# A change to a kernel

A Trainium2 kernel in Tile. Each change is traced through the code before it is run; then its result is given, and at the end why.

## The inputs

From the reference program:

~~~python
D_MODEL = 1024
BATCH = 1
SEQ = 256
DEPTH = 2
HEAD_DIM = 64
N_HEADS_MOBA = 6
N_HEADS_MLA = 4
N_HEADS_FOX = 6
MOBA_BLOCK = 256
MOBA_TOPK = 3
MOBA_Q_BLOCK = 32
Q_BLOCK = 128
MLA_Q_RANK = 256
MLA_KV_RANK = 128
MLA_NOPE_DIM = 64
MLA_ROPE_DIM = 32
MLA_V_DIM = 64
MLA_QK_DIM = MLA_NOPE_DIM + MLA_ROPE_DIM
ROPE_THETA = 10000.0
T5_BUCKETS = 32
T5_MAX_DIST = 1024
D_FF = 2816
CONV_WIDTH = 3
NORM_EPS = 1e-6
NEG_INF = -1e30
W_MOBA = N_HEADS_MOBA * HEAD_DIM
W_MLA = N_HEADS_MLA * MLA_V_DIM
W_FOX = N_HEADS_FOX * HEAD_DIM
MIX_WIDTH = W_MOBA + W_MLA + W_FOX
PROJ_SIZES = (W_MOBA, W_MOBA, W_MOBA, MLA_Q_RANK, MLA_KV_RANK, MLA_ROPE_DIM, W_FOX, W_FOX, W_FOX, N_HEADS_FOX)
PROJ_COLS = sum(PROJ_SIZES)
kernel_name = "hymba_moba_mla_fox_convffn"
_drawn_inputs = setup_inputs
def setup_inputs(seed: int = 0) -> dict:
    key = jax.random.key(seed)
    ks = jax.random.split(key, 20)
    f32 = jnp.float32
    def nrm(k, shape, fan_in):
        return jax.random.normal(k, shape, f32) * (fan_in ** -0.5)
    def gain(k, shape):
        return 1.0 + 0.1 * jax.random.normal(k, shape, f32)
    L = DEPTH
    return {
        "x": jax.random.normal(ks[0], (BATCH, SEQ, D_MODEL), f32),
        "rel_bias": 0.5 * jax.random.normal(ks[1], (T5_BUCKETS, N_HEADS_MOBA), f32),
        "ln_mix_pre": gain(ks[2], (L, D_MODEL)),
        "ln_mix_post": gain(ks[3], (L, D_MODEL)),
        "ln_ffn_pre": gain(ks[4], (L, D_MODEL)),
        "ln_ffn_post": gain(ks[5], (L, D_MODEL)),
        "w_in": nrm(ks[6], (L, D_MODEL, PROJ_COLS), D_MODEL),
        "b_f": 2.0 + 0.5 * jax.random.normal(ks[7], (L, N_HEADS_FOX), f32),
        "q_norm": gain(ks[8], (L, MLA_Q_RANK)),
        "kv_norm": gain(ks[9], (L, MLA_KV_RANK)),
        "w_uq": nrm(ks[10], (L, MLA_Q_RANK, N_HEADS_MLA * MLA_QK_DIM), MLA_Q_RANK),
        "w_ukv": nrm(ks[11], (L, MLA_KV_RANK, N_HEADS_MLA * (MLA_NOPE_DIM + MLA_V_DIM)), MLA_KV_RANK),
        "w_o": nrm(ks[12], (L, MIX_WIDTH, D_MODEL), MIX_WIDTH),
        "w_up": nrm(ks[13], (L, D_MODEL, 2 * D_FF), D_MODEL),
        "conv_w": nrm(ks[14], (L, CONV_WIDTH, 2 * D_FF), CONV_WIDTH),
        "conv_b": 0.01 * jax.random.normal(ks[15], (L, 2 * D_FF), f32),
        "w_down": nrm(ks[16], (L, D_FF, D_MODEL), D_FF),
    }
def setup_inputs(seed=0):
    import zlib
    import numpy as np
    out = dict(_drawn_inputs(seed))
    spreads = {}
    factors = {'conv_b': 4.448}
    for name, (base, spread) in spreads.items():
        noise = np.random.default_rng([zlib.crc32(name.encode()), seed]).standard_normal(out[name].shape)
        drawn = base * np.exp(spread * noise) if base else spread * noise
        out[name] = __import__('jax').numpy.asarray(drawn.astype(out[name].dtype))
    for name, factor in factors.items():
        out[name] = (out[name] * factor).astype(out[name].dtype)
    return out
~~~

## The kernel

This version passes the check below.

~~~python
import math
from contextlib import ExitStack
import numpy as np
import concourse.bass as bass
import concourse.tile as tile
from concourse import mybir
from concourse._compat import with_exitstack
F32 = mybir.dt.float32
F32R = mybir.dt.float32r
AF = mybir.ActivationFunctionType
ALU = mybir.AluOpType
AX = mybir.AxisListType
D = 1024
S = 256
L = 2
HA, HB, HC = 6, 4, 6
PCOLS = 2726
FF = 2816
NJ = FF // 128
EXP_SET, GELU_SET = "natural_log_exp_and_others", "gelu_apprx_tanh_and_others"
NI = NJ // 2
AHEAD = 6
WBUFS = 8
RBUFS = 5
SKEW = 4
EPS = 1e-6
NEG = -1e30
QK = 96
C_U, C_M, C_R = 0, 128, 384
C_W = C_R + 2 * 96
def _consts():
    d = np.zeros((128, 256 + C_W), np.float32)
    c = d[:, 256:]
    p = np.arange(128)
    d[p, p] = 1.0
    c[:, C_U:C_U + 128] = (p[:, None] <= p[None, :])
    d[p, 128 + 127 - p] = 1.0
    j = np.arange(256)
    c[:, C_M:C_M + 256] = np.where(j[None, :] <= p[:, None] + 128, 0.0, NEG)
    inv = (np.float32(10000.0) ** (-np.arange(16, dtype=np.float32) / np.float32(16))).astype(np.float32)
    ang = np.arange(S, dtype=np.float32)[:, None] * inv[None, :]
    cos, sin = np.cos(ang).astype(np.float32), np.sin(ang).astype(np.float32)
    s = np.float32(QK ** -0.5)
    for t in range(2):
        r = slice(t * 128, (t + 1) * 128)
        tab = np.concatenate([cos[r], cos[r], sin[r], cos[r] * s, cos[r] * s, sin[r] * s], axis=1)
        c[:, C_R + t * 96:C_R + (t + 1) * 96] = tab
    n = np.arange(S)
    large = 16 + (np.log(np.maximum(n, 1).astype(np.float32) / np.float32(16))
                  / np.float32(math.log(64)) * np.float32(16)).astype(np.int32)
    bucket = np.where(n < 16, n, np.minimum(large, 31))
    oh = np.zeros((32, 256), np.float32)
    oh[bucket[255 - n], n] = 1.0
    return d, oh
@with_exitstack
def kernel_body(ctx: ExitStack, tc: tile.TileContext, x, rel_bias, ln_mix_pre, ln_mix_post,
                             ln_ffn_pre, ln_ffn_post, w_in, b_f, q_norm, kv_norm, w_uq, w_ukv, w_o,
                             w_up, conv_w, conv_b, w_down, cst_d, oh_d, out):
    nc = tc.nc
    pool = lambda n, b, **k: ctx.enter_context(tc.tile_pool(name=n, bufs=b, **k))
    const = pool("const", 1)
    raw = pool("raw", RBUFS)
    wpool = pool("wpool", WBUFS)
    xtp = pool("xtp", 2)
    q4 = pool("q4", 7)
    lay = pool("lay", 1)
    work = pool("work", 2)
    small = pool("small", 4)
    wk_p = pool("wkp", 8, space=bass.MemoryType.PSUM)
    drm = pool("drm", 1, space=bass.MemoryType.DRAM)
    def wk():
        return wk_p.tile([128, 512], F32, name="wk")
    def acc():
        return [wk(), wk()]
    def t2(shape, dt=F32):
        return work.tile(shape, dt, name="t2", bufs=4)
    def bcast(ap, n):
        return bass.AP(tensor=ap.tensor, offset=ap.offset, ap=[[0, 128], [1, n]])
    def feat_pair():
        xx = xtp.tile([128, 8, 2, S], F32R, name="xx")
        return xx[:, :, 0, :], xx[:, :, 1, :]
    def both(ah, k):
        a = ah[:, k, :]
        p = [list(v) for v in a.ap]
        p[-1][1] = 2 * S
        return bass.AP(tensor=a.tensor, offset=a.offset, ap=p)
    def tok(t):
        return slice(t * 128, t * 128 + 128)
    xt = [const.tile([128, D], F32, name=f"x{t}") for t in range(2)]
    x_v = x.rearrange("b (t p) d -> (b t) p d", p=128)
    cst = const.tile([128, C_W], F32, name="cst")
    ident = const.tile([128, 128], F32, name="ident")
    def gain(ap):
        g = lay.tile([128, D], F32, name="gain", bufs=2)
        nc.sync.dma_start(g, bcast(ap, D))
        return g
    ctx.enter_context(tc.manual_schedule())
    g0 = work.tile([128, D], F32, name="g0", tag="scr", bufs=2)
    nc.gpsimd.memset(g0, 0.0)
    oh = work.tile([32, 256 + HA], F32, name="oh", tag="pr", bufs=4)
    for c in (slice(0, 512), slice(512, 1024)):
        nc.sync.dma_start(xt[0][:, c], x_v[0][:, c])
    nc.scalar.dma_start(ident, cst_d[:, 0:128])
    nc.scalar.dma_start(g0[0:1, :], ln_mix_pre[0:1])
    ones = work.tile([128, 128], F32, name="ones", tag="pr", bufs=4)
    nc.vector.memset(ones, 0.0)
    nc.vector.memset(ones[0:1, :], 1.0)
    warm = t2([128, 512])
    nc.vector.memset(warm, 0.0)
    mhalf = const.tile([128, 1], F32, name="mhalf")
    nc.vector.memset(mhalf, -0.5)
    epsb = const.tile([128, 1], F32, name="epsb")
    nc.vector.memset(epsb, EPS)
    umat = cst[:, C_U:C_U + 128]
    onec = const.tile([128, 1], F32, name="onec")
    nc.vector.memset(onec, 1.0)
    onem = onec.to_broadcast([128, 128])
    mask = cst[:, C_M:C_M + 256]
    wps = wk()
    nc.tensor.matmul(wps, ones, warm, start=True, stop=True)
    gps0 = acc()
    for i in range(2):
        nc.tensor.matmul(gps0[i], ones, g0[:, 512 * i:512 * i + 512], start=True, stop=True)
    def plan():
        for l in range(L):
            wi = w_in[l].rearrange("(k p) c -> p k c", p=128)
            def nat_slabs(nm, c0, n):
                for h in range(4):
                    yield (l, nm, h), (wi[:, 2 * h:2 * h + 2, c0:c0 + n], (2, n))
            def qk_slabs(nm, c0):
                for i in range(6):
                    k = 4 * (i % 2)
                    yield (l, nm, i), (wi[:, k:k + 4, c0 + 256 * (i // 2):c0 + 256 * (i // 2) + 256], (4, 256))
            yield from nat_slabs("c", 1152, 416)
            yield from nat_slabs("v", 768, 384)
            qa_ = list(qk_slabs("qa", 0))
            yield from qa_[:2]
            yield (l, "uq", 0), (w_uq[l].rearrange("(k p) c -> p k c", p=128), (2, 384))
            yield (l, "uk", 0), (w_ukv[l], (512,))
            yield from qa_[2:]
            yield from nat_slabs("f", 2336, 390)
            yield from qk_slabs("qc", 1568)
            wo = w_o[l].rearrange("(k p) c -> k p c", p=128)
            for i in range(8):
                yield (l, "o", i), (wo[i], (1024,))
            wu = w_up[l].rearrange("(k p) c -> p k c", p=128)
            wd = w_down[l].rearrange("(k p) c -> k p c", p=128)
            for i in range(NI + 1):
                if i < 2:
                    for h in range(4):
                        yield (l, "gu", 4 * i + h), ([wu[:, 2 * h:2 * h + 2, c0 + 256 * i:c0 + 256 * i + 256]
                                                      for c0 in (0, FF)], (2, 2, 256))
                elif i < NI:
                    for nm, c0 in (("g", 0), ("u", FF)):
                        for h in range(2):
                            yield (l, nm, 2 * i + h), (wu[:, 4 * h:4 * h + 4, c0 + 256 * i:c0 + 256 * i + 256],
                                                       (4, 256))
                if i:
                    for a in range(2):
                        yield (l, "d", 2 * i - 2 + a), (wd[2 * i - 2 + a], (1024,))
    slabs = list(plan())
    index = {k: i for i, (k, _) in enumerate(slabs)}
    loaded = {}
    nxt = [0]
    staged = []
    nxd = [0]
    done = [0]
    left = [{"d": 4}.get(k[1], 2) for k, _ in slabs]
    hold = [False]
    def shaped(t, shp):
        v = t[:, :int(np.prod(shp))]
        if len(shp) == 3:
            return v.rearrange("p (a g b) -> p a g b", g=shp[1], b=shp[2])
        return v if len(shp) == 1 else v.rearrange("p (a b) -> p a b", b=shp[-1])
    def fetch(upto=10 ** 6, eng=None):
        while nxd[0] < min(nxt[0] + RBUFS, len(slabs), upto):
            _, (src, shp) = slabs[nxd[0]]
            nxd[0] += 1
            st = raw.tile([128, 1024], F32, name="st")
            if len(shp) == 3:
                for g in range(2):
                    nc.sync.dma_start(shaped(st, shp)[:, :, g, :], src[g])
            else:
                (eng or nc.sync).dma_start(shaped(st, shp), src)
            staged.append(st)
    lows = []
    def hi_next():
        key, (_, shp) = slabs[nxt[0]]
        nxt[0] += 1
        n = int(np.prod(shp))
        st = staged.pop(0)
        h = wpool.tile([128, 1024], F32R, name="wh")
        lo = wpool.tile([128, 1024], F32R, name="wl")
        nc.scalar.activation(h[:, :n], st[:, :n], AF.Copy)
        lows.append((h, lo, st, n))
        loaded[key] = (shaped(h, shp), shaped(lo, shp))
    def lo_next():
        if lows:
            h, lo, st, n = lows.pop(0)
            nc.vector.tensor_tensor(lo[:, :n], st[:, :n], h[:, :n].bitcast(F32), op=ALU.subtract)
    def split_next():
        hi_next()
        lo_next()
    def split_last():
        hi_next()
        lo_next()
    def convert(upto):
        fetch()
        while lows:
            lo_next()
        while nxt[0] <= min(upto, len(slabs) - 1) and nxt[0] - done[0] < WBUFS:
            split_next()
            fetch()
    def slab(key):
        i = index[key]
        convert(i if hold[0] else i + AHEAD)
        assert key in loaded, key
        left[i] -= 1
        done[0] += left[i] == 0
        return loaded[key]
    def mm3(o, stat, mov, start, stop):
        nc.tensor.matmul(o, stat[0], mov[0], start=start, stop=False)
        nc.tensor.matmul(o, stat[0], mov[1], start=False, stop=False)
        nc.tensor.matmul(o, stat[1], mov[0], start=False, stop=stop)
    def mm3s(o, pairs, start, stop):
        n = len(pairs)
        for i, (stat, mov) in enumerate(pairs):
            nc.tensor.matmul(o, stat[0], mov[0], start=start and i == 0, stop=False)
            nc.tensor.matmul(o, stat[0], mov[1], start=False, stop=False)
        for i, (stat, mov) in enumerate(pairs):
            nc.tensor.matmul(o, stat[1], mov[0], start=False, stop=stop and i == n - 1)
    def split(src, dh, dl):
        nc.scalar.activation(dh, src, AF.Copy)
        nc.vector.tensor_tensor(dl, src, dh.bitcast(F32), op=ALU.subtract)
    def rstd(ms):
        r = small.tile([128, 1], F32, name="r")
        nc.gpsimd.tensor_tensor(r, ms, epsb, op=ALU.add)
        nc.gpsimd.tensor_tensor(r, r, mhalf, op=ALU.pow)
        return r
    HALF = (slice(0, 512), slice(512, 1024))
    def rstd2(src, then=None):
        junk = work.tile([128, 512], mybir.dt.bfloat16, name="junk", bufs=1)
        ms = small.tile([128, 2], F32, name="ms")
        r = small.tile([128, 2], F32, name="r")
        for i in range(2):
            nc.scalar.activation(junk, src[i], AF.Square, scale=1.0 / 32, accum_out=ms[:, i:i + 1])
            if i == 0 and then is not None:
                then()
        def fin():
            nc.gpsimd.tensor_tensor(r[:, 0:1], ms[:, 0:1], epsb, op=ALU.add)
            nc.gpsimd.tensor_tensor(r[:, 1:2], r[:, 0:1], ms[:, 1:2], op=ALU.add)
            nc.gpsimd.tensor_tensor(r[:, 0:1], r[:, 1:2], mhalf, op=ALU.pow)
            return r[:, 0:1]
        return fin
    def scr():
        return work.tile([128, D], F32, name="scr", bufs=2)
    def prenorm(t, g, then=None, mid=None):
        fin = rstd2([xt[t][:, c] for c in HALF], then)
        if mid is not None:
            mid()
        r = fin()
        hn = scr()
        for i in range(2):
            nc.vector.scalar_tensor_tensor(hn[:, HALF[i]], xt[t][:, HALF[i]], r, g[i], op0=ALU.mult, op1=ALU.mult)
        return hn
    def to_feat(t, hn, xh, xl):
        for q in range(2):
            ps = wk().rearrange("p (c f) -> p c f", c=4)
            for c in range(4):
                nc.tensor.transpose(ps[:, c, :], hn[:, (4 * q + c) * 128:(4 * q + c + 1) * 128], ident)
            s = (slice(None), slice(4 * q, 4 * q + 4), tok(t))
            split(ps, xh[s], xl[s])
    def postnorm(t, a, g, dst=None, mid=None):
        fin = rstd2(a)
        y = scr()
        for i in (0, 1):
            nc.vector.tensor_tensor(y[:, HALF[i]], a[i], g[:, HALF[i]], op=ALU.mult)
        if mid is not None:
            mid()
        r = fin()
        for c in HALF:
            nc.vector.scalar_tensor_tensor(xt[t][:, c], y[:, c], r, xt[t][:, c], op0=ALU.mult, op1=ALU.add)
            if dst is not None:
                nc.sync.dma_start(dst[:, c], xt[t][:, c])
    def halves(g):
        return [g[:, c] for c in HALF]
    wbias = const.tile([128, HA, S], F32, name="wbias")
    hk = []
    def bias_loads():
        nc.gpsimd.dma_start(oh[:, :256], oh_d)
        nc.gpsimd.dma_start(oh[:, 256:], rel_bias)
    def bias_start():
        ps = wk()
        nc.tensor.matmul(ps[:HA, :256], oh[:, 256:], oh[:, :256], start=True, stop=True)
        rr = work.tile([HA, 384], F32, name="rr", tag="pr", bufs=4)
        nc.vector.memset(rr[:, 256:], NEG)
        nc.vector.tensor_copy(rr[:, :256], ps[:HA, :256])
        sd = drm.tile([HA, 384], F32, name="sd")
        nc.gpsimd.dma_start(sd, rr)
        jm = work.tile([128, 128], F32, name="jm", tag="pr", bufs=4)
        nc.gpsimd.dma_start(jm, cst_d[:, 128:256])
        hk.append(xtp.tile([128, HA, S], F32, name="hk", tag="xx"))
        nc.gpsimd.dma_start(hk[0], bass.AP(tensor=sd.tensor, offset=sd.offset, ap=[[1, 128], [384, HA], [1, S]]))
        hk.append(jm)
    def bias_end():
        for i in range(3):
            ps = wk()
            nc.tensor.matmul(ps, hk[1], hk[0][:, 2 * i:2 * i + 2, :].rearrange("p a b -> p (a b)"),
                             start=True, stop=True)
            nc.scalar.activation(wbias[:, 2 * i:2 * i + 2, :].rearrange("p a b -> p (a b)"), ps, AF.Copy)
    act_set = nc.scalar.preload_act_table_set
    out_v = out.rearrange("b (t p) d -> (b t) p d", p=128)
    identr = const.tile([6, 6], F32R, name="identr")
    hn_next = [None, None]
    for l in range(L):
        lc = lay.tile([128, 390], F32, name="lc")
        if l == 0:
            xh, xl = feat_pair()
        else:
            xh, xl = nx
        vs = [q4.tile([128, 1024], F32, name="q4") for _ in range(2)]
        qs = [q4.tile([128, 4, S], F32, name="q4") for _ in range(2)]
        def vtile(kind, t, h):
            if kind == "a":
                return vs[0][:, t * 384 + h * 64:t * 384 + h * 64 + 64]
            if kind == "c":
                return vs[1][:, t * 384 + h * 64:t * 384 + h * 64 + 64]
            return vs[t][:, 768 + h * 64:768 + h * 64 + 64]
        def feat(i):
            return qs[i // 4][:, i % 4, :]
        def nat_piece(ps, nm, t, n, h):
            wh, wl = slab((l, nm, h))
            mm3s(ps[:, :n], [((xh[:, 2 * h + k, tok(t)], xl[:, 2 * h + k, tok(t)]), (wh[:, k, :], wl[:, k, :]))
                             for k in range(2)], h == 0, h == 3)
        def nat(nm, t, n):
            ps = wk()
            for h in range(4):
                nat_piece(ps, nm, t, n, h)
            return ps
        cT_ = lay.tile([128, 2, 3, S], F32R, name="cT", tag="b6")
        cT = [cT_[:, 0], cT_[:, 1]]
        kr = lay.tile([128, 2, 32], F32, name="kr")
        sp = lay.tile([128, 2, 6], F32, name="sp")
        def rope(dst, src, tab, nh):
            cs = tab[:, None, 0:32].to_broadcast([128, nh, 32])
            sn = tab[:, None, 32:48].to_broadcast([128, nh, 16])
            a = work.tile([128, 2, HB, 32], F32, name="rp", tag="junk", bufs=1)[:, :, :nh, :]
            nc.vector.tensor_tensor(a[:, 1, :, 0:16], src[:, :, 16:32], sn, op=ALU.mult)
            nc.vector.tensor_tensor(a[:, 1, :, 16:32], src[:, :, 0:16], sn, op=ALU.mult)
            nc.vector.tensor_tensor(a[:, 0], src, cs, op=ALU.mult)
            nc.vector.tensor_tensor(dst[:, :, 0:16], a[:, 0, :, 0:16], a[:, 1, :, 0:16], op=ALU.subtract)
            nc.vector.tensor_tensor(dst[:, :, 16:32], a[:, 0, :, 16:32], a[:, 1, :, 16:32], op=ALU.add)
        def c_norm(t, ps):
            sq = t2([128, 384])
            cn = t2([128, 384])
            for o, n in ((0, 256), (256, 128)):
                ms = small.tile([128, 1], F32, name="ms")
                nc.scalar.activation(sq[:, o:o + n], ps[:, o:o + n], AF.Square, scale=n ** -0.5, accum_out=ms)
                r = rstd(ms)
                nc.vector.scalar_tensor_tensor(cn[:, o:o + n], ps[:, o:o + n], r, lc[:, o:o + n],
                                               op0=ALU.mult, op1=ALU.mult)
            rope(kr[:, t:t + 1, :], ps[:, None, 384:416], cst[:, C_R + 96 * t:C_R + 96 * t + 48], 1)
            return cn
        def c_feat(t, cn):
            pt = wk()
            for c in range(3):
                nc.tensor.transpose(pt[:, c * 128:c * 128 + 128], cn[:, c * 128:c * 128 + 128], ident)
            split(pt[:, :384].rearrange("p (c f) -> p c f", c=3), cT[0][:, :, tok(t)], cT[1][:, :, tok(t)])
        def f_end(t, ps):
            z = small.tile([128, 6], F32, name="z")
            nc.vector.tensor_tensor(z, ps[:, 384:390], lc[:, 384:390], op=ALU.add)
            nc.scalar.activation(vs[1][:, t * 384:t * 384 + 384], ps[:, :384], AF.Copy)
            az = small.tile([128, 6], F32, name="az")
            nc.vector.scalar_tensor_tensor(az, z, -1.0, z, op0=ALU.mult, op1=ALU.max)
            e = small.tile([128, 6], F32, name="e")
            nc.scalar.activation(e, az, AF.Exp, scale=-1.0)
            u = small.tile([128, 6], F32, name="u")
            nc.vector.tensor_scalar(u, e, 1.0, None, op0=ALU.add)
            lg = small.tile([128, 6], F32, name="lg")
            nc.scalar.activation(lg, u, AF.Ln)
            nc.vector.scalar_tensor_tensor(e, u, -1.0, e, op0=ALU.add, op1=ALU.subtract)
            nc.vector.tensor_tensor(lg, lg, e, op=ALU.subtract)
            nc.vector.tensor_scalar(z, z, -1.0, 0.0, op0=ALU.mult, op1=ALU.max)
            nc.vector.tensor_tensor(sp[:, t, :], z, lg, op=ALU.add)
        def proj(o, nm, i, a, k0, ah, al):
            wh, wl = slab((l, nm, 2 * i + k0 // 4))
            c = slice(a * 128, a * 128 + 128)
            mm3s(o, [((wh[:, k % 4, c], wl[:, k % 4, c]), (ah[:, k, :], al[:, k, :])) for k in range(k0, k0 + 4)],
                 k0 == 0, k0 == 4)
        def qk_end(i, ps, base):
            for a in range(2):
                f = 2 * i + a
                nc.scalar.activation(feat(base + f), ps[:, a, :], AF.Copy, scale=0.125 if f < 3 else 1.0)
        def qk_group(nm, i, base):
            ps = wk().rearrange("p (a b) -> p a b", a=2)
            for a in range(2):
                for k0 in (0, 4):
                    proj(ps[:, a, :], nm, i, a, k0, xh, xl)
            qk_end(i, ps, base)
        qbk = []
        qk_nat = {}
        def mla_up(t):
            uqh, uql = slab((l, "uq", 0))
            ukh, ukl = slab((l, "uk", 0))
            s_ = float(np.float32(QK ** -0.5))
            ps = wk()
            for k in range(2):
                mm3(ps[:, :384], (cT[0][:, k, tok(t)], cT[1][:, k, tok(t)]), (uqh[:, k, :], uql[:, k, :]),
                    k == 0, k == 1)
            pq = ps[:, :384].rearrange("p (h e) -> p h e", e=QK)
            qn = t2([128, HB, QK])
            nc.scalar.activation(qn[:, :, :64], pq[:, :, :64], AF.Copy, scale=s_)
            rope(qn[:, :, 64:], pq[:, :, 64:], cst[:, C_R + 96 * t + 48:C_R + 96 * t + 96], HB)
            pk_ = wk()
            mm3(pk_, (cT[0][:, 2, tok(t)], cT[1][:, 2, tok(t)]), (ukh, ukl), True, True)
            pk = pk_.rearrange("p (h e) -> p h e", e=128)
            kn = t2([128, HB, QK])
            nc.scalar.activation(kn[:, :, :64], pk[:, :, :64], AF.Copy)
            nc.vector.tensor_copy(kn[:, :, 64:], kr[:, t:t + 1, :].to_broadcast([128, HB, 32]))
            nc.scalar.activation(vs[t][:, 768:].rearrange("p (h e) -> p h e", e=64), pk[:, :, 64:], AF.Copy)
            qk_nat[t] = (qn, kn)
        def mla_feat(t):
            for src, dst in zip(qk_nat[t], qbk):
                pt = wk()
                for h in range(HB):
                    nc.tensor.transpose(pt[:QK, h * 128:h * 128 + 128], src[:, h, :], ident)
                nc.scalar.activation(dst[:QK, :, tok(t)], pt[:QK].rearrange("p (h q) -> p h q", h=HB), AF.Copy)
        nb = []
        fx = {}
        def fox_sum():
            gps = wk()
            nc.tensor.matmul(gps[:6, 16:144], sp[:, 0, :], umat, start=True, stop=True)
            nc.tensor.matmul(gps[:6, 144:272], sp[:, 0, :], onem, start=True, stop=False)
            nc.tensor.matmul(gps[:6, 144:272], sp[:, 1, :], umat, start=False, stop=True)
            nc.tensor.matmul(gps[:, 0:6], umat, sp[:, 0, :], start=True, stop=True)
            nc.tensor.matmul(gps[:, 6:12], onem, sp[:, 0, :], start=True, stop=False)
            nc.tensor.matmul(gps[:, 6:12], umat, sp[:, 1, :], start=False, stop=True)
            gr = t2([6, 2, S], F32R)
            split(gps[:6, 16:272], gr[:, 0, :], gr[:, 1, :])
            g = lay.tile([128, 12], F32, name="g")
            nc.vector.tensor_copy(g, gps[:, :12])
            fx["g"], fx["gr"] = g, gr
            nb.extend(lay.tile([128, HC, 128 * (t + 1)], F32, name=f"nb{t}", tag=("b3", "b6")[t]) for t in range(2))
        def fox_bias(i):
            g, gr = fx["g"], fx["gr"]
            ps = wk().rearrange("p (a b) -> p a b", a=2)
            for a in range(2):
                sel = identr[:, 2 * i + a:2 * i + a + 1].to_broadcast([6, 128])
                nc.tensor.matmul(ps[:, a, :], sel, gr[:, 0, :], start=True, stop=False)
                nc.tensor.matmul(ps[:, a, :], sel, gr[:, 1, :], start=False, stop=True)
            for a in range(2):
                h = 2 * i + a
                for t in range(2):
                    n = 128 * (t + 1)
                    nc.vector.scalar_tensor_tensor(nb[t][:, h, :], ps[:, a, :n], g[:, 6 * t + h:6 * t + h + 1],
                                                   mask[:, 256 - n:], op0=ALU.subtract, op1=ALU.add)
        def pair_qk(hds):
            scs = [wk() for _ in hds]
            for t in range(2):
                for (q, k, _, _, _), sc in zip(hds, scs):
                    if t == 0:
                        nc.tensor.matmul(sc[:, :128], q[:, :128], k[:, :128], start=True, stop=True)
                    else:
                        nc.tensor.matmul(sc[:, 128:384], q[:, 128:], k, start=True, stop=True)
            return scs
        RG = (slice(0, 128), slice(128, 384))
        def softmax_exp(hds, scs):
            res = []
            for hd, sc in zip(hds, scs):
                nm = small.tile([128, 2], F32, name="nm")
                sm = small.tile([128, 2], F32, name="sm")
                pr = work.tile([128, 384], F32, name="pr", bufs=4)
                for t in range(2):
                    nc.vector.tensor_tensor_reduce(out=pr[:, RG[t]], in0=sc[:, RG[t]], in1=hd[2][t], scale=-1.0,
                                                   scalar=3.0e38, op0=ALU.add, op1=ALU.min,
                                                   accum_out=nm[:, t:t + 1])
                    nc.scalar.activation(pr[:, RG[t]], pr[:, RG[t]], AF.Exp, scale=-1.0,
                                         bias=nm[:, t:t + 1], accum_out=sm[:, t:t + 1])
                res.append((pr, sm))
            return res
        def softmax_div(res):
            for pr, sm in res:
                ri = small.tile([128, 2], F32, name="ri")
                nc.vector.reciprocal(ri, sm)
                for t in range(2):
                    nc.vector.tensor_scalar(pr[:, RG[t]], pr[:, RG[t]], ri[:, t:t + 1], None, op0=ALU.mult)
            return [pr for pr, _ in res]
        def pair_t(prs):
            out = []
            for pr in prs:
                pT = wk()
                for kb in range(3):
                    nc.tensor.transpose(pT[:, kb * 128:kb * 128 + 128], pr[:, kb * 128:kb * 128 + 128], ident)
                pS = work.tile([128, 384], F32, name="pS", bufs=2)
                nc.scalar.activation(pS, pT[:, :384], AF.Copy)
                out.append(pS)
            return out
        def pair_pv(hds, pSs, o):
            for (_, _, _, v, r), pS in zip(hds, pSs):
                nc.tensor.matmul(o[r, :], v[0], pS[:, :256], start=True, stop=False)
            for (_, _, _, v, r), pS in zip(hds, pSs):
                nc.tensor.matmul(o[r, 128:], v[1], pS[:, 256:], start=False, stop=True)
        def heads():
            for h in range(HA):
                r = slice(64 * (h % 2), 64 * (h % 2) + 64)
                yield (lambda h=h, r=r: (feat(h // 2)[r], feat(3 + h // 2)[r], [wbias[:, h, 128:], wbias[:, h, :]],
                                         [vtile("a", t, h) for t in range(2)], r))
            for h in range(HB):
                r = slice(64 * (h % 2), 64 * (h % 2) + 64)
                yield (lambda h=h, r=r: (qbk[0][:QK, h, :], qbk[1][:QK, h, :], [mask[:, 128:], mask],
                                         [vtile("b", t, h) for t in range(2)], r))
            for h in range(HC):
                r = slice(64 * (h % 2), 64 * (h % 2) + 64)
                yield (lambda h=h, r=r: (feat(6 + h // 2)[r], feat(9 + h // 2)[r], [nb[0][:, h, :], nb[1][:, h, :]],
                                         [vtile("c", t, h) for t in range(2)], r))
        def small_loads():
            nc.sync.dma_start(lc[:, :256], bcast(q_norm[l], 256))
            nc.sync.dma_start(lc[:, 256:384], bcast(kv_norm[l], 128))
            nc.sync.dma_start(lc[:, 384:390], bcast(b_f[l], 6))
        if l == 0:
            act_set(EXP_SET)
            fetch(1)
            hn = [prenorm(0, gps0, lambda: [nc.scalar.dma_start(xt[1][:, c], x_v[1][:, c]) for c in HALF]), None]
            fetch(2, nc.scalar)
            split_next()
            fetch(4, nc.scalar)
            to_feat(0, hn[0], xh, xl)
        else:
            hn = hn_next
        cps = [wk(), wk()]
        vps = [wk(), wk()]
        def c_piece(t, h):
            nat_piece(cps[t], "c", t, 416, h)
        def v_piece(t, h):
            nat_piece(vps[t], "v", t, 384, h)
        def v_end(t):
            nc.scalar.activation(vs[0][:, 384 * t:384 * t + 384], vps[t][:, :384], AF.Copy)
        if l == 0:
            hold[0] = True
            c_piece(0, 0)
            split_next()
            c_piece(0, 1)
            hn[1] = prenorm(1, gps0)
            split_next()
            bias_loads()
            to_feat(1, hn[1], xh, xl)
            small_loads()
            nc.sync.dma_start(cst[:, C_R:], cst_d[:, 256 + C_R:])
            hold[0] = False
            for t, h in ((1, 0), (1, 1), (0, 2), (1, 2), (0, 3), (1, 3)):
                c_piece(t, h)
            nc.vector.tensor_copy(identr, ident[:6, :6])
            cn = [c_norm(t, cps[t]) for t in range(2)]
            bias_start()
            for h in range(4):
                for t in range(2):
                    v_piece(t, h)
            nc.sync.dma_start(cst[:, :C_R], cst_d[:, 256:256 + C_R])
            v_end(0)
            v_end(1)
            c_feat(0, cn[0])
            c_feat(1, cn[1])
        else:
            small_loads()
            hold[0] = False
            c_piece(0, 0)
            c_piece(0, 1)
            c_piece(0, 2)
            c_piece(0, 3)
            cn0 = c_norm(0, cps[0])
            for h in range(3):
                v_piece(0, h)
            to_feat(1, hn[1], xh, xl)
            v_piece(0, 3)
            v_end(0)
            for h in range(4):
                c_piece(1, h)
            cn1 = c_norm(1, cps[1])
            c_feat(0, cn0)
            for h in range(4):
                v_piece(1, h)
            v_end(1)
            c_feat(1, cn1)
        qk_group("qa", 0, 0)
        mla_up(0)
        mla_up(1)
        qk_group("qa", 1, 0)
        g_post = gain(ln_mix_post[l])
        qbk.extend(q4.tile([128, 4, S], F32, name="q4") for _ in range(2))
        qs.append(q4.tile([128, 4, S], F32, name="q4"))
        mla_feat(0)
        if l == 0:
            bias_end()
        mh, ml = feat_pair()
        fill = []
        def f_fill(t):
            st = {}
            def piece(h):
                if h == 0:
                    st["ps"] = wk()
                nat_piece(st["ps"], "f", t, 390, h)
                if h == 3:
                    f_end(t, st["ps"])
            return [(1.0, lambda h=h: piece(h)) for h in range(4)]
        def q_fill(nm, i, base):
            st = {}
            def piece(a, k0):
                if a == 0 and k0 == 0:
                    st["ps"] = wk().rearrange("p (a b) -> p a b", a=2)
                proj(st["ps"][:, a, :], nm, i, a, k0, xh, xl)
                if a == 1 and k0 == 4:
                    qk_end(i, st["ps"], base)
            return [(1.44, lambda a=a, k0=k0: piece(a, k0)) for a in range(2) for k0 in (0, 4)]
        fill += q_fill("qa", 2, 0) + [(1.05, lambda: mla_feat(1))] + f_fill(0) + f_fill(1) + q_fill("qc", 0, 6) + [(1.0, fox_sum)]
        q2 = q_fill("qc", 1, 6)
        for i in range(3):
            fill += [q2[i]] + [q2[3]] * (i == 2) + [(0.5, lambda i=i: fox_bias(i))]
        wacc = {}
        def wo_piece(t, k):
            if t not in wacc:
                wacc[t] = acc()
            a = wacc[t]
            wh, wl = slab((l, "o", k))
            for n in range(2):
                c = slice(n * 512, n * 512 + 512)
                mm3(a[n], (mh[:, k, tok(t)], ml[:, k, tok(t)]), (wh[:, c], wl[:, c]), k == 0, k == 7)
        def pump(us):
            while fill and us > fill[0][0] / 2:
                c, f = fill.pop(0)
                f()
                us -= c
            return us
        hl = list(heads())
        hd, pr, pS = {}, {}, {}
        def step(n, per, ahead=0.5):
            m = n - 1
            hd[n] = [hl[2 * n](), hl[2 * n + 1]()]
            sc = pair_qk(hd[n])
            if m >= 0:
                pS[m] = pair_t(pr[m])
            e = softmax_exp(hd[n], sc)
            had = pump(min(1.45, per))
            pr[n] = softmax_div(e)
            had = pump(per * ahead - 1.45 + had)
            if m >= 0:
                values(m)
            pump(per * (1 - ahead) + had)
        def values(m):
            o = wk()[:, :256]
            pair_pv(hd[m], pS[m], o)
            split(o, mh[:, m, :], ml[:, m, :])
        step(0, 6.9)
        total = sum(c for c, _ in fill)
        for n in range(1, 5):
            step(n, total / 4)
        pump(1e9)
        g_fpre = gain(ln_ffn_pre[l])
        fill += q_fill("qc", 2, 6)
        step(5, 6.0, 1.0)
        pump(1e9)
        for n, wo in ((6, ((0, 0), (0, 1), (0, 2))), (7, ((0, 3), (0, 4)))):
            fill += [(1.4, lambda t=t, k=k: wo_piece(t, k)) for t, k in wo]
            step(n, 1.4 * len(wo))
            pump(1e9)
        act_set(GELU_SET)
        wo_piece(1, 0)
        pS[7] = pair_t(pr[7])
        wo_piece(0, 5)
        wo_piece(0, 6)
        values(7)
        wo_piece(1, 1)
        wo_piece(0, 7)
        hold[0] = True
        for k in (2, 3):
            wo_piece(1, k)
        lo_next()
        postnorm(0, wacc[0], g_post, mid=hi_next)
        lo_next()
        hn0 = prenorm(0, halves(g_fpre), mid=hi_next)
        for k in (4, 5, 6):
            wo_piece(1, k)
        fh, fl = feat_pair()
        to_feat(0, hn0, fh, fl)
        wo_piece(1, 7)
        lo_next()
        fetch()
        hi_next()
        postnorm(1, wacc[1], g_post, mid=split_last)
        lo_next()
        fetch()
        hn1 = prenorm(1, halves(g_fpre), mid=hi_next)
        lo_next()
        split_next()
        hold[0] = False
        ct = t2([88, 2, 128])
        cw = conv_w[l].rearrange("k (j p) -> (k j) p", p=128)
        nc.sync.dma_start(ct[:, 0, :], cw[0:88])
        nc.sync.dma_start(ct[:44, 1, :], cw[88:132])
        nc.sync.dma_start(ct[44:88, 1, :], conv_b[l].rearrange("(j p) -> j p", p=128))
        cv = lay.tile([128, 176], F32, name="cv")
        def conv_prep():
            ps = wk()
            nc.tensor.transpose(ps[:, 0:88], ct[:, 0, :], ident[:88, :88])
            nc.tensor.transpose(ps[:, 88:176], ct[:, 1, :], ident[:88, :88])
            nc.vector.tensor_copy(cv, ps[:, :176])
        def up_nat(i, t, mid=None):
            ps = wk()
            for h in range(4):
                if mid is not None and h == 3:
                    mid()
                wh, wl = [w.rearrange("p k g c -> p k (g c)") for w in slab((l, "gu", 4 * i + h))]
                mm3s(ps, [((fh[:, 2 * h + k, tok(t)], fl[:, 2 * h + k, tok(t)]), (wh[:, k, :], wl[:, k, :]))
                          for k in range(2)], h == 0, h == 3)
            nc.scalar.activation(un[t][:, i, :], ps, AF.Copy)
        def up_feat(i, us):
            for a in range(2):
                for t in range(2):
                    for g in range(2):
                        nc.tensor.transpose(us[a][:, g, tok(t)], un[t][:, i, 256 * g + 128 * a:256 * g + 128 * a + 128],
                                            ident)
            conv_glu(i, us)
        def up(i, us, parts, mid=None):
            for n, (g, a) in enumerate(parts):
                if mid is not None and n == 2:
                    mid()
                ps = wk()
                c = slice(a * 128, a * 128 + 128)
                for k0 in (0, 4):
                    wh, wl = slab((l, "gu"[g], 2 * i + k0 // 4))
                    for k in range(k0, k0 + 4):
                        nc.tensor.matmul(ps, wh[:, k % 4, c], both(fh, k), start=k == 0, stop=False)
                    for k in range(k0, k0 + 4):
                        nc.tensor.matmul(ps[:, :S], wl[:, k % 4, c], fh[:, k, :], start=False, stop=k == 7)
                if a not in us:
                    us[a] = t2([128, 2, S])
                nc.scalar.activation(us[a][:, g, :], ps[:, S:], AF.Copy)
                nc.vector.tensor_tensor(us[a][:, g, :], ps[:, :S], us[a][:, g, :], op=ALU.add)
        def conv_glu(i, us, parts=(0, 1)):
            if i not in hs:
                hp = q4.tile([128, 2, 2, S], F32R, name="hp", tag="q4")
                hs[i] = [(hp[:, a, 0, :], hp[:, a, 1, :]) for a in range(2)]
            ys, ges = {}, {}
            for a in parts:
                j = 2 * i + a
                y = t2([128, 2, S])
                for g in range(2):
                    cj = 22 * g + j
                    nc.scalar.activation(y[:, g, :], us[a][:, g, :], AF.Identity, scale=cv[:, 88 + cj:89 + cj],
                                         bias=cv[:, 132 + cj:133 + cj])
                ys[a] = y
            for a in parts:
                j = 2 * i + a
                y, u = ys[a], us[a]
                for g in range(2):
                    cj = 22 * g + j
                    nc.vector.scalar_tensor_tensor(y[:, g, 1:], u[:, g, :S - 1], cv[:, 44 + cj:45 + cj],
                                                   y[:, g, 1:], op0=ALU.mult, op1=ALU.add)
                    nc.vector.scalar_tensor_tensor(y[:, g, 2:], u[:, g, :S - 2], cv[:, cj:cj + 1],
                                                   y[:, g, 2:], op0=ALU.mult, op1=ALU.add)
                ge = work.tile([128, S], F32, name="ge", tag="pr", bufs=4)
                nc.scalar.activation(ge, y[:, 0, :], AF.Gelu_apprx_tanh)
                ges[a] = ge
            for a in parts:
                hv = work.tile([128, S], F32, name="hv", tag="pr", bufs=4)
                nc.vector.tensor_tensor(hv, ges[a], ys[a][:, 1, :], op=ALU.mult)
                split(hv, *hs[i][a])
        ac = []
        hs = {}
        def down(i, t, ns=(0, 1)):
            for n in ns:
                c = slice(n * 512, n * 512 + 512)
                for a in range(2):
                    j = 2 * i + a
                    wh, wl = slab((l, "d", j))
                    mm3(ac[t][n], (hs[i][a][0][:, tok(t)], hs[i][a][1][:, tok(t)]), (wh[:, c], wl[:, c]),
                        j == 0, j == NJ - 1)
        un = [q4.tile([128, 2, 512], F32, name="un", tag="q4") for _ in range(2)]
        def feat_us():
            return [wk().rearrange("p (a b) -> p a b", a=2) for _ in range(2)]
        up_nat(0, 0)
        up_nat(1, 0, mid=lambda: to_feat(1, hn1, fh, fl))
        up_nat(0, 1)
        conv_prep()
        up_nat(1, 1)
        up_feat(0, feat_us())
        late = []
        last = l == L - 1
        for i in range(2, NI):
            us = {}
            if i < NI - 1:
                up(i, us, ((0, 0), (0, 1), (1, 0), (1, 1)), (lambda: up_feat(1, feat_us())) if i == 2 else None)
                conv_glu(i, us)
            else:
                for a in range(2):
                    up(i, us, ((0, a), (1, a)))
                    conv_glu(i, us, (a,))
                if not last:
                    act_set(EXP_SET)
            if i == 2:
                ac.extend(acc() for _ in range(2))
            if i == 4:
                g_fpost = gain(ln_ffn_post[l])
            if i == 5 and not last:
                g_pre = gain(ln_mix_pre[l + 1])
            for j in ((0, 1) if i == 2 else (i - 1,)):
                down(j, 0)
                if j >= NI - SKEW:
                    late.append(j)
                else:
                    down(j, 1)
        down(late.pop(0), 1)
        down(NI - 1, 0)
        late.append(NI - 1)
        hold[0] = True
        postnorm(0, ac[0], g_fpost, out_v[0] if last else None)
        if not last:
            hn_next[0] = prenorm(0, halves(g_pre))
        down(late.pop(0), 1)
        for n in range(2):
            for j in late:
                if n and j == NI - 1 and not last:
                    xh, xl = feat_pair()
                    to_feat(0, hn_next[0], xh, xl)
                    nx = [xh, xl]
                down(j, 1, (n,))
        if not last:
            convert(index[(l + 1, "c", 3)])
        def two():
            fetch()
            if not last:
                hi_next()
                hi_next()
                lo_next()
        postnorm(1, ac[1], g_fpost, out_v[1] if last else None, mid=two)
        if not last:
            lo_next()
            hn_next[1] = prenorm(1, halves(g_pre), mid=two)
            lo_next()
_INS = ['x', 'rel_bias', 'ln_mix_pre', 'ln_mix_post', 'ln_ffn_pre', 'ln_ffn_post', 'w_in', 'b_f', 'q_norm',
        'kv_norm', 'w_uq', 'w_ukv', 'w_o', 'w_up', 'conv_w', 'conv_b', 'w_down']
_OUTS = [((1, 256, 1024), 'float32')]
def kernel(**inputs):
    import concourse.bacc as _bacc
    import concourse.tile as _tile
    from concourse.bass_utils import run_bass_kernel_spmd as _run
    nc = _bacc.Bacc("TRN2", target_bir_lowering=False, num_devices=1)
    arrays, args = {}, []
    cst, oh = _consts()
    data = {n: inputs[n] for n in _INS}
    data["cst"], data["oh"] = cst, oh
    for name, a in data.items():
        a = np.ascontiguousarray(np.asarray(a))
        arrays[f"in_{name}_dram"] = a
        args.append(nc.dram_tensor(f"in_{name}_dram", a.shape, mybir.dt.from_np(a.dtype), kind="ExternalInput").ap())
    for i, (shape, dtype) in enumerate(_OUTS):
        args.append(nc.dram_tensor(f"out_{i}_dram", shape, mybir.dt.from_np(np.dtype(dtype)),
                                   kind="ExternalOutput").ap())
    with _tile.TileContext(nc) as tc:
        kernel_body(tc, *args)
    r = _run(nc, [arrays], core_ids=[0])
    return r.results[0]["out_0_dram"]
~~~

## The check

Each version is built for the chip and then run in the instruction-level simulator with its race detector on. The run must end, and the outputs must be finite and agree with the reference within bounds. A version can fail by a data race, a semaphore race, a deadlock, NaN or inf, wrong values, a read of memory that it has not written, or a refusal by the build. The simulator fills memory that was never written with NaN and refuses most reads of bytes that still belong to an earlier tile. Tile gives a tile its slot at its first write; tiles of one tag take their slots in the order in which the code first writes them, while other ready work may be reordered; a deadlock over slots is found when the kernel is built. The race detector takes semaphore waits and drains, with what follows from them, as order. Queue order serves between TensorE's matmuls and transposes, except in the row-tile case below; on another engine it does not order a compute instruction's write after an earlier compute instruction's read, whatever the distance. It also counts as data races, when nothing orders them, two engines on one PSUM bank and 32-partition quadrant, reads included; two matmuls from different row tiles of one tiling mode into one bank and quadrant; and two Pool instructions in which different Q7 cores both read or both write the same 16 partitions, the cores being counted from each operand's start partition. A wait on an engine's compute instruction covers its earlier compute instructions. Most reads of SBUF or PSUM bytes last written under another tensor's name are refused, padding included.

## Change 1, to the kernel above

~~~diff
--- before.py
+++ after.py
@@ -184,13 +184,20 @@
                 (eng or nc.sync).dma_start(shaped(st, shp), src)
             staged.append(st)
     lows = []
+    extra = {}
+    apart = set()
     def hi_next():
         key, (_, shp) = slabs[nxt[0]]
         nxt[0] += 1
         n = int(np.prod(shp))
         st = staged.pop(0)
-        h = wpool.tile([128, 1024], F32R, name="wh")
-        lo = wpool.tile([128, 1024], F32R, name="wl")
+        if key in extra:
+            h, lo = extra.pop(key)
+            apart.add(key)
+            done[0] += 1
+        else:
+            h = wpool.tile([128, 1024], F32R, name="wh")
+            lo = wpool.tile([128, 1024], F32R, name="wl")
         nc.scalar.activation(h[:, :n], st[:, :n], AF.Copy)
         lows.append((h, lo, st, n))
         loaded[key] = (shaped(h, shp), shaped(lo, shp))
@@ -199,9 +206,6 @@
             h, lo, st, n = lows.pop(0)
             nc.vector.tensor_tensor(lo[:, :n], st[:, :n], h[:, :n].bitcast(F32), op=ALU.subtract)
     def split_next():
-        hi_next()
-        lo_next()
-    def split_last():
         hi_next()
         lo_next()
     def convert(upto):
@@ -216,7 +220,7 @@
         convert(i if hold[0] else i + AHEAD)
         assert key in loaded, key
         left[i] -= 1
-        done[0] += left[i] == 0
+        done[0] += left[i] == 0 and key not in apart
         return loaded[key]
     def mm3(o, stat, mov, start, stop):
         nc.tensor.matmul(o, stat[0], mov[0], start=start, stop=False)
@@ -313,8 +317,8 @@
     identr = const.tile([6, 6], F32R, name="identr")
     hn_next = [None, None]
     for l in range(L):
-        lc = lay.tile([128, 390], F32, name="lc")
         if l == 0:
+            lc = lay.tile([128, 390], F32, name="lc")
             xh, xl = feat_pair()
         else:
             xh, xl = nx
@@ -513,7 +517,7 @@
                 r = slice(64 * (h % 2), 64 * (h % 2) + 64)
                 yield (lambda h=h, r=r: (feat(6 + h // 2)[r], feat(9 + h // 2)[r], [nb[0][:, h, :], nb[1][:, h, :]],
                                          [vtile("c", t, h) for t in range(2)], r))
-        def small_loads():
+        def small_loads(l):
             nc.sync.dma_start(lc[:, :256], bcast(q_norm[l], 256))
             nc.sync.dma_start(lc[:, 256:384], bcast(kv_norm[l], 128))
             nc.sync.dma_start(lc[:, 384:390], bcast(b_f[l], 6))
@@ -544,7 +548,7 @@
             split_next()
             bias_loads()
             to_feat(1, hn[1], xh, xl)
-            small_loads()
+            small_loads(0)
             nc.sync.dma_start(cst[:, C_R:], cst_d[:, 256 + C_R:])
             hold[0] = False
             for t, h in ((1, 0), (1, 1), (0, 2), (1, 2), (0, 3), (1, 3)):
@@ -561,7 +565,6 @@
             c_feat(0, cn[0])
             c_feat(1, cn[1])
         else:
-            small_loads()
             hold[0] = False
             c_piece(0, 0)
             c_piece(0, 1)
@@ -685,12 +688,16 @@
         lo_next()
         fetch()
         hi_next()
-        postnorm(1, wacc[1], g_post, mid=split_last)
+        def three():
+            hi_next()
+            lo_next()
+            hi_next()
+        postnorm(1, wacc[1], g_post, mid=three)
+        lo_next()
         lo_next()
         fetch()
         hn1 = prenorm(1, halves(g_fpre), mid=hi_next)
         lo_next()
-        split_next()
         hold[0] = False
         ct = t2([88, 2, 128])
         cw = conv_w[l].rearrange("k (j p) -> (k j) p", p=128)
@@ -798,6 +805,14 @@
                     act_set(EXP_SET)
             if i == 2:
                 ac.extend(acc() for _ in range(2))
+            if i == 6:
+                ex = xtp.tile([128, 8, 2, S], F32R, name="xx").rearrange("p a b c -> p (a b c)")
+                for j in range(2):
+                    extra[(l, "d", 2 * (NI - SKEW) + j)] = [ex[:, 2048 * j + 1024 * n:2048 * j + 1024 * n + 1024]
+                                                            for n in range(2)]
+                if not last:
+                    lc = lay.tile([128, 390], F32, name="lc")
+                    small_loads(l + 1)
             if i == 4:
                 g_fpost = gain(ln_ffn_post[l])
             if i == 5 and not last:
@@ -812,8 +827,10 @@
         down(NI - 1, 0)
         late.append(NI - 1)
         hold[0] = True
-        postnorm(0, ac[0], g_fpost, out_v[0] if last else None)
+        fetch()
+        postnorm(0, ac[0], g_fpost, out_v[0] if last else None, mid=None if last else hi_next)
         if not last:
+            lo_next()
             hn_next[0] = prenorm(0, halves(g_pre))
         down(late.pop(0), 1)
         for n in range(2):
@@ -824,17 +841,19 @@
                     nx = [xh, xl]
                 down(j, 1, (n,))
         if not last:
-            convert(index[(l + 1, "c", 3)])
+            fetch()
+            split_next()
+            hi_next()
         def two():
+            lo_next()
             fetch()
-            if not last:
-                hi_next()
-                hi_next()
-                lo_next()
-        postnorm(1, ac[1], g_fpost, out_v[1] if last else None, mid=two)
+            hi_next()
+            hi_next()
+        postnorm(1, ac[1], g_fpost, out_v[1] if last else None, mid=None if last else two)
         if not last:
             lo_next()
-            hn_next[1] = prenorm(1, halves(g_pre), mid=two)
+            lo_next()
+            hn_next[1] = prenorm(1, halves(g_pre), mid=hi_next)
             lo_next()
 _INS = ['x', 'rel_bias', 'ln_mix_pre', 'ln_mix_post', 'ln_ffn_pre', 'ln_ffn_post', 'w_in', 'b_f', 'q_norm',
         'kv_norm', 'w_uq', 'w_ukv', 'w_o', 'w_up', 'conv_w', 'conv_b', 'w_down']
~~~

### Trace

1. The hunks in order.
 - `hi_next`: a key in `extra` takes its h/lo from `extra` instead of `wpool`, joins `apart`, and bumps `done[0]`.
 - `split_last` is removed; its one user now uses `three`.
 - `slab`: `done` is not bumped for keys in `apart`.
 - `lc` is allocated at l == 0 at the top, and for layer 1 inside layer 0's i == 6. `small_loads` takes `l`, and layer 1's call moves to i == 6.
 - The mix-to-FFN part has `mid=three`, an added `lo_next()` and a removed `split_next()`.
 - i == 6 allocates an `xtp` tile `ex` (tag xx, 2 slots) for the keys d 14 and d 15.
 - The tail has new `fetch`, `hi_next` and `lo_next` calls, and `convert` is replaced.

2. Is `lc` bound in closures? `lc` is a local of the kernel function. `small_loads(l)` reads the free variable `lc`, assigned just before the call. `c_norm` and `f_end` use `lc` as well, and the current binding is the layer 1 tile. Pool `lay` has bufs=1, so the second `lc` waits for the release of the first, whose last reader is `f_end` of layer 0 in the attention part, long before i == 6. The DMA on `nc.sync` follows that release, so no cycle forms. The parameter `l` shadows the outer one and `q_norm[l+1]` is index 1, in range. `small_loads` at i == 6 is the layer 0 function, and its `lc` is a shared cell.

3. The xtp slots. The allocations by first write in layer 0 are xx(xh,xl), hk, then mh/ml, then fh/fl. hk has its own shape [128,6,256], smaller than the maximum. mh takes xh's slot or hk's slot. At step 0 `values` has not run. The first write of mh comes at step 1, `values(0)`. hk is free after `bias_end`. xh is read until the q_fill "qc" 2. fh is first written after the qc reads are over, so it takes xh's slot. `ex` is the next tile and needs mh's slot, whose last reader is `wo_piece(1,7)`. Next comes `feat_pair` in the tail, for layer 1's xh. It needs fh's slot (last read by `up` i = 10) or ex's slot (last read by down j = 15).

4. When is `ex` first written? It happens in `hi_next` for key d 14, which depends on conversion timing. The plan yields, at i = 8, g/u 16 and 17, then d 14 and d 15. In the code, `up(8)` comes before `down(7)`. NI - SKEW = 7, so the keys are (l,"d",14) and (l,"d",15), i.e. down(7). With AHEAD 6, `slab(key)` converts up to i+6. The plan index of d14, relative to i = 8's g16 at index b, is b+4 (g16, g17, u16, u17, d14, d15). A conversion of d14 can thus be triggered by slab b-2, which is d12 at the end of block 7.

5. Is `extra` set before d14 is converted? It is set in iteration i == 6, after `up(6)` and `conv_glu(6)`. During `up(6)` the slab keys reach u13, and the conversion limit is that index +6. Block 6 is g12,g13,u12,u13,d10,d11 and block 7 is g14..d13. From u13 at offset 3, +6 is offset 9, which is u15. d14 is at offset 16, so the entries exist in time.

6. What do `done` and `nxt` do? The condition is `nxt - done < WBUFS`, 8 wpool pairs. An extra key adds 1 to nxt and 1 to done at once, so the pair count is unchanged, and the `apart` guard stops a second count. In the loop the bump happens inside `split_next`, consistently.

7. Can down(7,1) be late? j = 7 >= NI-SKEW = 7, so at i = 8 down(7,0) runs and 7 goes to late; 8 and 9 follow. After the loop come `down(late.pop(0),1)` for 7, then `down(10,0)`, then late = [8,9,10]. `left` for d is 4: down(j,t) calls slab for n=2, a=2, so each j key is called twice per t, 4 in total. Layer 0's d16..d21 are 6 slabs held. After down(7,1) the `ex` tile has no more readers, and layer 1's xh is written later.

8. Count the pairs held at the tail. After down(10,0), done covers everything but d16..d21, so 6 pairs are alive. Formerly d14/15 were released by down(7,1) before that point, and the next-layer keys were converted by slab up to i+6. In down(10,0) the slab of d21 wants index+6, limited by the count 8, so 2 of layer 1's keys (c0, c1) are converted: nxt-done = 8. Let D = index(d21)+1; then nxt = D+2. With `hold[0]=True` no more convert goes beyond i.

9. Is the new `mid=hi_next` in postnorm(0) legal? It converts c2 with a 9th wpool pair: nxt = D+3, 6 pairs held, 9 alive against 8 slots. The 9th tile's first write (scalar) waits for the release of one of the 8 slots. Slots come free on the last read, and d16/17 are released only after `down(8,1)`, which is traced after postnorm(0). Does the held count really reach 8 before?

10. Correct step 8 by looking at d16's status. late = [7,8,9] when down(7,1) runs. During down(7,1) the convert is for index(d14)+6, small. In the loop at i = 10, down(9,0) needs d18,d19. In order, the pairs alive are d16..d21 (6) when down(10,0) is called. The convert in slab d20: upto = index(d20)+6 = D+4. Loop: nxt <= D+4 and nxt-done < 8. Now done = D-6, so nxt stops at D+2. Two next-layer pairs, c0 and c1, exist. The slots are 8 = 6+2, all full.

11. Then `postnorm(0, mid=hi_next)` issues the activation into a 9th `wh`. What comes before it in the order? `down(late.pop(0),1)` after prenorm is down(8,1): at this point late = [8,9,10]. It is traced after postnorm(0) and prenorm(0). So the 9th wh waits for d16's wh release, which needs down(8,1)'s matmuls on PE. Do these depend on anything later on ACT or DVE?

12. Follow PE: down(8,1) reads hs[8], d16, d17 and ac[1], all ready. The PE queue order before it is down(10,0), and no PE work sits in postnorm or prenorm. So the matmuls proceed while ACT blocks on the 9th wh. In the scheduled program the allocation can resolve if the release comes from an instruction traced later that does not depend on it, but under `manual_schedule` each engine's order is the code's. The question is whether an allocation can wait for a release whose accessor is not yet traced.13. Does the passing code hold such a forward wait? In the mix part, `prenorm(0, ..., mid=hi_next)` leaves one entry in `lows`. Then `wo_piece(1,4)` calls `convert`, whose `fetch()` runs before `lo_next`. That is five staged tiles plus the one pending, a sixth `st` against RBUFS 5, with its release traced one line later. Slot waits on a later-traced reader therefore resolve there when the reader is independent. Here `down(8,1)` reads ac[1], hs[8], d16 and d17, all written earlier. Nothing blocked on ACT, nor the `lo` subtract on DVE, feeds it. No cycle closes, and the cost is stall time.

14. Pair counts elsewhere. In the mix part at `hold[0] = True`, o2..o7 plus gu0 and gu1 are alive. wo_piece(1,2) and (1,3) release two (6), and two `hi_next` calls give 8. wo 4..7 go (4), then one, two in `three`, and one in prenorm make 8. In the tail after the downs: c0, c1, c2, c3 (`split_next`), v0 (`hi_next`), v1 and v2 (`two`), v3 (prenorm) make 8.

15. Does `staged.pop(0)` ever meet an empty list? Before `three`, `fetch()` fills 5 and three pops follow, then another `fetch()`. In the tail `fetch()` precedes each group. On the last layer `fetch` ends at `len(slabs)` and `mid=None` skips every pop. No underflow.

16. Is each hi paired with its lo before use? `three` has two hi and one lo with one pending, leaving two, and two `lo_next()` follow. `two` starts with a lo for v0, then two hi; two lo follow, and v3's lo comes last. FIFO order is kept, so every `wl` is written before its matmul.

17. `ex` addressing: the flat view has 8*2*256 = 4096 columns. For j = 0 it covers 0..2047, for j = 1 2048..4095, each as h then lo of 1024. The `(1024,)` shape gives n = 1024, so it is fully written, as F32R like wpool. The ACT Copy and DVE subtract are on SBUF, legal. Layer 1's xh takes fh's slot after `up(10)`. Layer 1's mh takes ex's slot, free after down(7,1). Layer 1's own `ex` follows its mh, by the same order.

18. `lc`: the three DMAs cover columns 0..389, and every layer 1 read lies there. The DMAs wait for layer 0's `f_end` reads through the slot release. Copy is in every table set, so moving hi conversions across `act_set` does not change values.

19. Weighing: the riskiest new access is the ninth `wh`/`wl` pair in `postnorm(0, ..., mid=hi_next)`. It waits on `down(late.pop(0), 1)`, traced later, which depends only on finished work. The forecast is a pass, with deadlock over the wpool slots as the remaining risk.

Verdict before the run: it passes the check (chance of passing: 77 in 100).

### Result

The version passed the check.

## Why change 1 passed

A near version deadlocked:

~~~text
DeadlockException: Deadlock detected!
Tile wh_3546 (needed by I-3548, InstActivation from kernel.py::201) is waiting for a slot of tag 'wh' (without tag= or offset=, a tile's tag is its name) of pool 'wpool' (bufs=8); all of that tag's slots are held by wh_3349, wh_3379, wh_3429, wh_3443, wh_3508, wh_3512, wh_3528, wh_3531.
Tile st_3571 (needed by I-3572, InstDMACopy from kernel.py::184) is waiting for a slot of tag 'st' (without tag= or offset=, a tile's tag is its name) of pool 'raw' (bufs=5); all of that tag's slots are held by st_3455, st_3523, st_3525, st_3567, st_3569.
[cut]
~~~

From that version to this one:

~~~diff
--- before.py
+++ after.py
@@ -692,5 +692,4 @@
             hi_next()
             lo_next()
-            fetch()
             hi_next()
         postnorm(1, wacc[1], g_post, mid=three)
@@ -833,6 +832,5 @@
         if not last:
             lo_next()
-            hn_next[0] = prenorm(0, halves(g_pre), mid=hi_next)
-            lo_next()
+            hn_next[0] = prenorm(0, halves(g_pre))
         down(late.pop(0), 1)
         for n in range(2):
@@ -848,6 +846,6 @@
             hi_next()
         def two():
+            lo_next()
             fetch()
-            lo_next()
             hi_next()
             hi_next()
~~~

One of the tightest places is the last conversion before layer 1, `prenorm(1, halves(g_pre), mid=hi_next)`. By then the pairs of d16 to d21 are finished, and `wpool` holds c0, c1, c2, c3, v0, v1, v2 and now v3: eight pairs for `WBUFS = 8`. None can be released before layer 1, because each c pair is read by `c_piece(0, h)` and `c_piece(1, h)`. The second needs `to_feat(1, hn[1], xh, xl)`, whose `split` runs on ScalarE after this `hi_next`.

The near version also had `mid=hi_next` in `hn_next[0] = prenorm(0, ...)`, so the final one asked for a ninth pair. Its activation waits for a c slot, the c slot waits for `c_piece(1, h)`, and that waits for the ScalarE `split` behind the activation. The message fits: `wh_3546` waits while eight `wh` tiles are held. Their ids pair up as 3349/3379 (c0 from the last `slab` of `up(10)`, c1 from `down(9, 0)`), 3429/3443 (the two mids), 3508/3512 (`split_next`, `hi_next`) and 3528/3531 (`two`); this mapping is inferred. The `st_3571` wait likely follows from the stopped conversions.

The earlier overshoot is harmless: `down(late.pop(0), 1)` releases d16 and d17 without needing the stalled ScalarE. The deciding rule, slots per tag with release here by the last reader, together with each engine's written order under `manual_schedule`, fits the code and the message.

On a chip. No chip run of this version is shown, and a pass in the simulator leaves that open.

The trace in hindsight. The forecast was right. Step 14 decided it: its tail count, c0 to c3 and v0 to v3, recounts to eight. Steps 9 to 13 handle the ninth pair in `postnorm(0)` correctly, and the passing build settles that a slot may wait on the later-traced `down(late.pop(0), 1)`. Steps 8 and 10 misplace one thing. They let `down(10, 0)` convert c0 and c1, with six pairs alive when it is called. By the count `nxt[0] - done[0] < WBUFS`, c0 is converted at the last `slab` of `up(10)` and c1 at the first of `down(9, 0)`, so eight pairs are alive by then. The totals that the later steps use, `nxt` = D+2 and eight pairs, are right. The weighing in step 19 puts the risk on that ninth pair, whose release is near; a place with no slack is the tail's `prenorm(1)`, where one more pair closes a cycle through `to_feat(1, ...)`. Step 14 gave the number there but not why nine would be fatal. No step rested on left-out lines.

To carry over. When a change adds early weight conversions ahead of the next layer, count the pairs held at the last one, and ask whether a full pool's next release needs work queued behind that conversion on the same engine.
